# A change to a kernel

A Trainium2 kernel in raw Bass. Each change is traced through the code before it is run; then its result is given, and at the end why.

## The inputs

From the reference program:

~~~python
D_MODEL = 1024
BATCH = 1
SEQ = 512
DEPTH = 1
D_MIX = D_MODEL
CONV_CH = D_MIX // 2
CONV_GROUPS = 8
CONV_K = 3
ATT_HEADS = 8
ATT_W = D_MIX - CONV_CH
HEAD_DIM = ATT_W // ATT_HEADS
Q_BLOCK = 128
PROJ_COLS = 3 * CONV_CH + 3 * ATT_W + ATT_HEADS
PEER_HEADS = 8
N_KEYS = 128
N_EXPERTS = N_KEYS * N_KEYS
PEER_TOPK = 16
D_KEY = 256
TOKEN_CHUNK = 128
EPS = 1e-6
kernel_name = "hymba_conv_fox_peer_adaln_block"
_drawn_inputs = setup_inputs
def setup_inputs(seed: int = 0) -> dict:
    key = jax.random.key(seed)
    ks = jax.random.split(key, 17)
    nrm = jax.random.normal
    f32 = jnp.float32
    return {
        "x": nrm(ks[0], (BATCH, SEQ, D_MODEL), f32),
        "c": nrm(ks[1], (BATCH, D_MODEL), f32),
        "w_ada": nrm(ks[2], (DEPTH, D_MODEL, 6 * D_MODEL), f32) * (0.5 * D_MODEL ** -0.5),
        "b_ada": 0.01 * nrm(ks[3], (DEPTH, 6 * D_MODEL), f32),
        "norm1_g": 1.0 + 0.02 * nrm(ks[4], (DEPTH, D_MODEL), f32),
        "w_in": nrm(ks[5], (DEPTH, D_MODEL, PROJ_COLS), f32) * D_MODEL ** -0.5,
        "b_fgate": jax.random.uniform(ks[6], (DEPTH, ATT_HEADS), f32, 1.0, 4.0),
        "conv_w": nrm(ks[7], (DEPTH, CONV_K, CONV_CH), f32) * CONV_K ** -0.5,
        "q_norm_g": 1.0 + 0.02 * nrm(ks[8], (DEPTH, HEAD_DIM), f32),
        "k_norm_g": 1.0 + 0.02 * nrm(ks[9], (DEPTH, HEAD_DIM), f32),
        "w_out": nrm(ks[10], (DEPTH, D_MIX, D_MODEL), f32) * D_MIX ** -0.5,
        "norm2_g": 1.0 + 0.02 * nrm(ks[11], (DEPTH, D_MODEL), f32),
        "w_peer_q": nrm(ks[12], (DEPTH, D_MODEL, PEER_HEADS * D_KEY), f32) * D_MODEL ** -0.5,
        "sub_keys_1": nrm(ks[13], (DEPTH, N_KEYS, D_KEY // 2), f32) * (D_KEY // 2) ** -0.5,
        "sub_keys_2": nrm(ks[14], (DEPTH, N_KEYS, D_KEY // 2), f32) * (D_KEY // 2) ** -0.5,
        "expert_u": nrm(ks[15], (DEPTH, N_EXPERTS, D_MODEL), f32) * D_MODEL ** -0.5,
        "expert_v": nrm(ks[16], (DEPTH, N_EXPERTS, D_MODEL), f32) * 0.5,
    }
def setup_inputs(seed=0):
    import zlib
    import numpy as np
    out = dict(_drawn_inputs(seed))
    spreads = {}
    factors = {'b_ada': 3.659,
     'norm1_g': 4.715,
     'q_norm_g': 64.0,
     'k_norm_g': 64.0,
     'norm2_g': 39.632,
     'b_fgate': 16.799}
    for name, (base, spread) in spreads.items():
        noise = np.random.default_rng([zlib.crc32(name.encode()), seed]).standard_normal(out[name].shape)
        drawn = base * np.exp(spread * noise) if base else spread * noise
        out[name] = __import__('jax').numpy.asarray(drawn.astype(out[name].dtype))
    for name, factor in factors.items():
        out[name] = (out[name] * factor).astype(out[name].dtype)
    return out
~~~

## The kernel

This version passes the check below. Parts that the changes do not touch are left out, as marked.

~~~python
from contextlib import ExitStack
import concourse.bass as bass
from concourse import mybir
F32 = mybir.dt.float32
F32R = mybir.dt.float32r
BF16 = mybir.dt.bfloat16
U32 = mybir.dt.uint32
ALU = mybir.AluOpType
ACT = mybir.ActivationFunctionType
AX = mybir.AxisListType
P = 128
D = 1024
T = 512
DK = D // P
TT = T // P
HEADS = 8
HD = 64
CT = 4
TOPK = 16
NK = 128
PH = 8
EPS = 1e-6
LOWEST = -3.0e38
MASKED = -1.0e30
RING = 4
C_V, C_Q, C_CONV, C_OUT, C_PEER, C_U, C_E = 0, 4, 12, 24, 32, 48, 176
ADA = 48
# ... lines 28 to 34 left out
SM_C, SM_BADA, SM_G1, SM_G2, SM_CW, SM_GQ, SM_GK, SM_BF = 0, 8, 56, 64, 72, 84, 85, 86
SM_N = SM_BF + 1
def build(nc, x_t, small, w_fg, sub_keys, w_ada, w_front, out_t):
    gelu_dram = nc.dram_tensor("gelu_spill", (NK, P, T), F32).ap()
    gate_dram = nc.dram_tensor("gate_spill", (T // TOK_BLOCK, P, NK * TOK_BLOCK), F32).ap()
    with ExitStack() as ctx:
        def sb(name, shape, dt):
            return ctx.enter_context(nc.sbuf_tensor(name, shape, dt))
        def sem(name):
            return ctx.enter_context(nc.semaphore(name))
        raw = sb("raw", [P, RING, D], F32)
        whi = sb("whi", [P, RING, D], F32R)
        wlo = sb("wlo", [P, RING, D], F32R)
        xt = sb("xt", [P, DK, T], F32)
        ahi = sb("ahi", [P, DK, T], F32R)
        alo = sb("alo", [P, DK, T], F32R)
        sm = sb("sm", [P, SM_N], F32)
        mod = sb("mod", [P, ADA], F32)
# ... lines 53 to 58 stand in the diff
        ones = sb("ones", [P, P], F32)
        head_ones = sb("head_ones", [P, P], F32)
        iota_key = sb("iota_key", [P, NK], F32)
        iota_slot = sb("iota_slot", [P, TOPK], F32)
        maskb = sb("maskb", [P, P], BF16)
        stat = sb("stat", [P, 2, 4, TT], F32)
        area = (nc.sbuf_base + 31) // 32 * 32
        def at(name, kib, shape, dt):
            n = 4 if dt != BF16 else 2
            for d in shape[1:]:
                n *= d
# ... lines 70 to 76 stand in the diff
        fz = at("fz", 56, [HEADS, 6, T], F32)
        yhi = at("yhi", 0, [P, DK, T], F32R)
        ylo = at("ylo", 16, [P, DK, T], F32R)
        qn = at("qn", 32, [P, CT, T], F32)
        kn = at("kn", 40, [P, CT, T], F32)
        vt = at("vt", 48, [P, TT, T], F32)
        probs = [[at(f"probs{b}_{q}", 56 + 5 * b + q * (q + 1) / 4, [P, (q + 1) * P], F32) for q in range(TT)]
                 for b in range(2)]
        probs_t = [at(f"probs_t{k}", 66 + (0, 2, 3.5, 4.5)[k], [P, T - k * P], F32) for k in range(TT)]
        decay = at("decay", 71, [P, 2, T], F32)
        pick = at("pick", 75, [HEADS, HEADS * P], F32)
        zbuf = at("zbuf", 79, [P, T + 2], F32)
# ... lines 89 to 96 stand in the diff
        adasum2 = at("adasum2", 91.25, [P, D], F32)
        yconv = at("yconv", 95.25, [P, T], F32)
        cgate = at("cgate", 97.25, [P, T], F32)
        taps = at("taps", 99.25, [P, T], F32)
        pq = at("pq", 64, [P, 2, T], F32)
        scores = at("scores", 22, [P, TT, 2 * PH * NK], F32)
# ... lines 103 to 131 left out
        ps = ctx.enter_context(nc.psum_tensor("ps", [P, 8, 512], F32))
        raw_loaded = [sem(f"raw_loaded{s}") for s in range(RING)]
        hi_ready = sem("hi_ready")
        lo_ready = sem("lo_ready")
        chunk_used = sem("chunk_used")
        small_in = sem("small_in")
        x_in = sem("x_in")
        wfg_in = sem("wfg_in")
        keys_in = sem("keys_in")
        consts = sem("consts")
        exp_c = sem("exp_c")
        silu_ready = sem("silu_ready")
        ada1_in = [sem(f"ada1_in{k}") for k in range(DK)]
        ada1_summed = sem("ada1_summed")
        ada1_done = sem("ada1_done")
        ada2_in = [sem(f"ada2_in{k}") for k in range(ADA_RING)]
        ada2_used = sem("ada2_used")
# ... lines 149 to 158 stand in the diff
        wfg_hi_ready = sem("wfg_hi_ready")
        wfg_lo_ready = sem("wfg_lo_ready")
        v_taken = sem("v_taken")
        fg_done = sem("fg_done")
        fg_neg = sem("fg_neg")
        fg_ln = sem("fg_ln")
# ... lines 165 to 172 stand in the diff
        logits_done = sem("logits_done")
        logits_taken = sem("logits_taken")
        max_ready = sem("max_ready")
        exp_ready = sem("exp_ready")
        probs_ready = sem("probs_ready")
        pt_done = sem("pt_done")
# ... lines 179 to 212 left out
        def sh(part, k):
            return mod[:, part * DK + k:part * DK + k + 1]
        before, twice = 2, (2, 5)
        def step_chunks(h):
            first = before + h + sum(h > k for k in twice)
            return [first] + ([first + 1] if h in twice else [])
# ... lines 219 to 222 left out
        def group_gates(s, half):
            t0 = s % GROUP * TOK_GROUP + half * 4
            return gblock[:, s // GROUP, :].rearrange("p (i t) -> p t i", t=TOK_BLOCK)[:, t0:t0 + 4, :]
        def group_sums(part, half):
            both = ps[:, 2 * half:2 * half + 2, :].rearrange("p b (t n) -> p (b t) n", n=2 * NK)
            return both[:, :, part * NK:(part + 1) * NK]
        block = ctx.enter_context(nc.Block())
        @block.sync
        def _(sp):
            def load(c, slot, lo_before):
                if lo_before is not None:
                    sp.wait_ge(lo_ready, lo_before)
                sp.dma_start(raw[:, slot, :], w_front[c]).then_inc(raw_loaded[slot], 16)
            def load_front(c):
                load(c, c % RING, c - RING + 1 if c >= RING else None)
            sp.dma_start(sm[:, :], small).then_inc(small_in, 16)
# ... lines 239 to 250 stand in the diff
                load_front(c)
            sp.wait_ge(qk_ready, 2 * CT)
            def ada_load(a):
                if a >= ADA_RING:
                    sp.wait_ge(ada2_used, a - ADA_RING + 1)
                sp.dma_start(ada2[:, a % ADA_RING, :], ada_rows(a % DK, 2 + a // DK)).then_inc(ada2_in[a % ADA_RING], 16)
            for h in range(HEADS):
                ada_load(4 * h)
                ada_load(4 * h + 1)
                for n in step_chunks(h):
                    load_front(C_CONV + n + RING)
                ada_load(4 * h + 2)
                ada_load(4 * h + 3)
            for c in range(C_OUT + RING, C_U + 7):
                load_front(c)
            def u_step(e, q, s):
                load(C_U + 7 + e, (s + 3) % RING, C_U + 4 + e)
                sp.wait_ge(gelu_done, e + 3)
                sp.dma_start(gelu_dram[e], gout[:, s, :]).then_inc(gelu_stored[s], 16)
            def gate_store(b, buf):
                sp.wait_ge(scat_added, 8 * b + 10)
                sp.dma_start(gate_dram[b], gblock[:, buf, :]).then_inc(gate_stored[buf], 16)
            with sp.Fori(0, U_B // RING) as i:
                for s in range(RING):
                    u_step(i * RING + s, i, s)
            with sp.Fori(0, (U_C - U_B) // B_BODY) as i:
# ... lines 277 to 280 left out
            def gin_load(e, s):
                sp.dma_start(gin[:, s, :], gelu_dram[e]).then_inc(gin_in[s], 16)
            def gate_load(g, buf):
                sp.dma_start(gates[:, buf, :, :],
                             gate_dram.rearrange("b p n -> p b n")[:, :, bass.ts(g, GROUP * TOK_BLOCK)])\
                  .then_inc(gate_in[buf], 16)
            for b in range(2):
                sp.wait_ge(gate_stored[b], 16 * (T // TOK_BLOCK // 2 + 1))
            for b in range(2):
                gate_load(b, b)
            for s in range(RING):
                sp.wait_ge(gelu_stored[s], 32)
# ... lines 293 to 295 left out
            for s in range(RING):
                sp.wait_ge(gelu_stored[s], 16 * (NK // RING + 1))
            def v_step(e, s, chunk=True, ahead=True, group=None):
                if chunk:
                    load(C_E + 7 + e, (s + 3) % RING, C_E + 4 + e)
                if group is not None:
                    sp.wait_ge(prod_ready, e)
                    gate_load(group, (s // GROUP + 1) % 2)
                if ahead:
                    sp.wait_ge(prod_ready, e + 1)
# ... lines 306 to 308 left out
            with sp.Fori(1, NK // 8 - 1) as i:
# ... lines 310 to 314 left out
            for j in range(DK):
                sp.wait_ge(out_ready, j + 1)
                sp.dma_start(out_t[j * P:(j + 1) * P, :], xt[:, j, :]).then_inc(stored, 16)
            sp.wait_ge(stored, 16 * DK)
        @block.gpsimd
        def _(pool):
            g = nc.gpsimd
            g.memset(ones[:, :], 1.0).then_inc(consts, 1)
# ... lines 323 to 338 left out
            for b in range(P // HD):
                part = slice(b * HD, (b + 1) * HD)
                pool.wait_ge(consts, 11 + b)
                g.memset(head_ones[part, part], 1.0).then_inc(consts, 1)
            def lo_part(c, s):
                pool.wait_ge(hi_ready, c + 1)
                g.tensor_tensor(wlo[:, s, :], raw[:, s, :], whi[:, s, :].bitcast(F32), ALU.subtract)\
# ... lines 346 to 356 left out
        def _(act):
            a = nc.scalar
            def split(c, slot, loads, used):
                act.wait_ge(raw_loaded[slot], 16 * loads)
                if used is not None:
                    act.wait_ge(chunk_used, used)
                a.activation(whi[:, slot, :], raw[:, slot, :], ACT.Copy).then_inc(hi_ready, 1)
            def split_front(c):
                split(c, c % RING, c // RING + 1, c - RING + 1 if c >= RING else None)
            act.sem_inc(gelu_done, 2)
            act.sem_inc(scat_added, 2)
            for s in range(RING):
                act.sem_inc(gelu_stored[s], 16)
            for b in range(2):
# ... lines 371 to 398 stand in the diff
                a.activation(vt[:, t, :], ps[:, t, :], ACT.Copy).then_inc(v_taken, 1)
            act.wait_ge(fg_neg, 1)
            a.activation(fz[:, 3, :], fz[:, 2, :], ACT.Exp).then_inc(fg_ln, 1)
# ... lines 402 to 409 stand in the diff
                if i >= 2:
                    act.wait_ge(qss_ready, i - 1)
                a.activation(sq[:, i % 2, :], ps[:, i % 3, :], ACT.Square).then_inc(qsq_ready, 1)
                if i >= 1:
                    head_root(i - 1)
# ... lines 415 to 427 left out
            split_front(C_CONV + 3)
            head_root(2 * CT - 1)
            act.wait_ge(qk_ready, 2 * CT)
            conv_part(0)
            split_front(C_CONV + 4)
            decay_take(0)
            for h in range(HEADS + 1):
                if h < HEADS:
                    split_front(C_CONV + step_chunks(h)[0] + 3)
# ... lines 437 to 442 left out
                if h < HEADS:
                    act.wait_ge(max_ready, h + 1)
                    for q in range(TT):
                        pr = probs[h % 2][q]
                        a.activation(pr[:, :], pr[:, :], ACT.Exp, bias=stat[:, h % 2, 1, q:q + 1],
# ... lines 448 to 452 left out
                if h < HEADS:
                    for n in step_chunks(h)[1:]:
                        split_front(C_CONV + n + 3)
                        conv_part(n)
                if h + 1 < HEADS:
                    decay_take(h + 1)
# ... lines 459 to 467 stand in the diff
                if c >= 2:
                    act.wait_ge(scores_done, c - 1)
                a.activation(pq[:, c % 2, :], ps[:, c % 2, :], ACT.Copy).then_inc(pq_taken, 1)
            def u_step(e, q, s):
                split(None, (s + 3) % RING, q + (C_U // RING + 1 + (s >= 1)), e + C_U)
# ... lines 473 to 485 left out
            def take_scatter(g, s):
                for half in range(2):
                    act.wait_ge(scat_done, g * 2 + (half + 5))
                    a.activation(group_gates(s, half), group_sums(0, half), ACT.Copy).then_inc(scat_hi_taken, 1)
# ... lines 490 to 510 left out
            with act.Fori(0, NK // RING - 1) as i:
                for s in range(RING):
                    v_step(i * RING + s, i, s)
            for s in range(RING):
                e = NK - RING + s
                v_step(e, e // RING, s, chunk=e + 3 < NK, ahead=e + 2 < NK)
# ... lines 517 to 522 stand in the diff
            v.reciprocal(silu[:, 2, :], silu[:, 1, :])
# ... lines 524 to 552 stand in the diff
                else:
                    ins = v.scalar_tensor_tensor(total, tile, silu[:, 0, k:k + 1], total, ALU.mult, ALU.add)
                if ready is not None:
                    ins.then_inc(ready, 1)
# ... lines 557 to 582 stand in the diff
            v.tensor_scalar(fz[:, 0, :], ps[0:HEADS, 5, :], sm[0:HEADS, SM_BF:SM_BF + 1], None, ALU.add)
            dve.drain()
            v.tensor_scalar(fz[:, 1, :], fz[:, 0, :], -1.0, None, ALU.mult)
            v.tensor_scalar(fz[:, 5, :], fz[:, 0, :], 0.0, None, ALU.min)
            dve.drain()
            v.tensor_tensor(fz[:, 2, :], fz[:, 0, :], fz[:, 1, :], ALU.min).then_inc(fg_neg, 1)
            dve.wait_ge(fg_ln, 2)
            v.tensor_tensor(fz[:, 0, :], fz[:, 4, :], fz[:, 5, :], ALU.subtract)
            v.memset(fz[:, 1, :], 1.0)
            dve.drain()
# ... lines 593 to 601 stand in the diff
            def conv_part(n):
                i = n // 3
                if n % 3 == 1:
                    dve.wait_ge(cgate_ready, i + 1)
                    dve.wait_ge(chunk_used, C_CONV + n + 1)
                    v.tensor_tensor(zbuf[:, 2:T + 2], ps[:, conv_bank(n), :], cgate[:, :], ALU.mult).then_inc(z_ready, 1)
                    dve.drain()
                    w = [sm[:, SM_CW + 3 * i + k:SM_CW + 3 * i + k + 1] for k in range(3)]
                    v.tensor_scalar(taps[:, :], zbuf[:, 0:T], w[0], None, ALU.mult)
                    for k in (1, 2):
                        dve.drain()
                        v.scalar_tensor_tensor(taps[:, :], zbuf[:, k:T + k], w[k], taps[:, :], ALU.mult, ALU.add)
                    dve.drain()
                elif n % 3 == 2:
                    dve.wait_ge(chunk_used, C_CONV + n + 1)
                    v.tensor_tensor(yconv[:, :], ps[:, n % 2, :], taps[:, :], ALU.mult).then_inc(yconv_ready, 1)
                    dve.wait_ge(yconv_hi, i + 1)
                    v.tensor_tensor(ylo[:, i, :], yconv[:, :], yhi[:, i, :].bitcast(F32), ALU.subtract)\
                     .then_inc(yconv_lo, 1)
            def ada_late(tiles):
                for a in tiles:
                    if a % DK == 0 and a >= DK:
                        dve.wait_ge(adasum_done, a // DK)
                    dve.wait_ge(ada2_in[a % ADA_RING], 16 * (a // ADA_RING + 1))
                    dve.drain()
                    ada_term(adasum2[:, :], a % DK, ada2[:, a % ADA_RING, :], ada2_used)
            conv_part(1)
            for h in range(HEADS + 1):
                if h < HEADS:
# ... lines 631 to 634 left out
                    for q in range(TT):
                        n = (q + 1) * P
                        dve.wait_ge(logits_done, 4 * h + q + 1)
                        v.tensor_tensor_reduce(out=probs[b][q][:, :], in0=ps[:, 2 + q % 2, 0:n], in1=decay[:, b, 0:n],
                                               scale=1.0, scalar=LOWEST, op0=ALU.add, op1=ALU.max,
                                               accum_out=stat[:, b, 0, q:q + 1]).then_inc(logits_taken, 1)
                    dve.drain()
                    v.tensor_scalar(stat[:, b, 1, :], stat[:, b, 0, :], -1.0, None, ALU.mult).then_inc(max_ready, 1)
                    dve.wait_ge(exp_ready, 4 * h + 4)
                    v.reciprocal(stat[:, b, 3, :], stat[:, b, 2, :])
                    dve.drain()
                    for q in range(TT):
                        last = v.tensor_scalar(probs[b][q][:, :], probs[b][q][:, :], stat[:, b, 3, q:q + 1], None,
                                               ALU.mult)
                    last.then_inc(probs_ready, 1)
                    conv_part(step_chunks(h)[0])
                    ada_late(range(4 * h, 4 * h + 2))
                if h >= 2 and h % 2 == 0:
                    k = CT + h // 2 - 1
                    dve.wait_ge(att_hi, h // 2)
                    v.tensor_tensor(ylo[:, k, :], ps[:, 6, :], yhi[:, k, :].bitcast(F32), ALU.subtract)\
                     .then_inc(att_lo, 1)
                if h < HEADS:
                    for n in step_chunks(h)[1:]:
                        conv_part(n)
                    ada_late(range(4 * h + 2, 4 * h + 4))
# ... lines 661 to 678 stand in the diff
                dve.wait_ge(scores_done, c + 1)
                v.tensor_copy(scores[:, :, c * NK:(c + 1) * NK],
                              ps[:, 2 + c % 2, :].rearrange("p (t n) -> p t n", n=NK)).then_inc(scores_taken, 1)
            dve.drain()
            values = top_v[:, :, :].rearrange("p (h s) a -> p h s a", s=2)
            index_f = top_if[:, :, :].rearrange("p (h s) a -> p h s a", s=2)
            with dve.Fori(0, TT) as t:
                v.tensor_copy(sc_a[:, :, :].rearrange("p c n -> p (c n)"), scores[:, t, :])
                dve.drain()
                for c in range(2 * PH):
                    v.max(top_v[:, c, 0:8], sc_a[:, c, :])
                dve.drain()
# ... lines 691 to 693 left out
                dve.drain()
                for c in range(2 * PH):
                    v.max(top_v[:, c, 8:16], sc_b[:, c, :])
                dve.drain()
                for c in range(2 * PH):
                    v.max_index(top_i[:, c, 8:16], top_v[:, c, 8:16], sc_b[:, c, :])
                v.tensor_tensor(cand[:, :, :].rearrange("p h (a b) -> p h a b", b=TOPK),
                                values[:, :, 0, :].unsqueeze(3).to_broadcast([P, PH, TOPK, TOPK]),
                                values[:, :, 1, :].unsqueeze(2).to_broadcast([P, PH, TOPK, TOPK]), ALU.add)
                dve.drain()
# ... lines 704 to 706 left out
                dve.drain()
# ... lines 708 to 710 left out
                dve.drain()
                for h in range(PH):
                    v.max(best[:, h, 8:16], cand_b[:, h, :])
                dve.drain()
                for h in range(PH):
                    v.max_index(pos[:, h * TOPK + 8:(h + 1) * TOPK], best[:, h, 8:16], cand_b[:, h, :])
                v.tensor_tensor(picked[:, 2, bass.ts(t, P)].rearrange("p (h a) -> p h a", a=TOPK), best[:, :, :],
                                best[:, :, 0:1].to_broadcast([P, PH, TOPK]), ALU.subtract)
                dve.drain()
                v.tensor_scalar(pos_ab[:, 0, :], pos[:, :], 4, None, ALU.logical_shift_right)
                v.tensor_scalar(pos_ab[:, 1, :], pos[:, :], TOPK - 1, None, ALU.bitwise_and)
                dve.drain()
                v.tensor_copy(pos_f[:, :, :], pos_ab[:, :, :])
                dve.drain()
# ... lines 725 to 727 left out
                dve.drain()
                for k in range(2):
                    wide = hit[k][:, :, :].rearrange("p (h s) a -> p h s a", s=TOPK)
                    v.tensor_tensor(wide, wide,
                                    index_f[:, :, k, :].unsqueeze(2).to_broadcast([P, PH, TOPK, TOPK]), ALU.mult)
                dve.drain()
                for k in range(2):
                    v.tensor_reduce(picked[:, k, bass.ts(t, P)], hit[k][:, :, :], AX.X, ALU.add)
                dve.drain()
# ... lines 737 to 739 left out
            v.tensor_reduce(esum[:, 0, :], grouped, AX.X, ALU.add)
            dve.drain()
            v.reciprocal(esum[:, 1, :], esum[:, 0, :])
            dve.drain()
            v.tensor_tensor(grouped, grouped, esum[:, 1, :].unsqueeze(2).to_broadcast([P, TT * PH, TOPK]),
                            ALU.mult).then_inc(gates_ready, 1)
# ... lines 746 to 749 left out
            v.tensor_tensor(gate_lo[:, :], ps[:, 2, :], gate_hi[:, :].bitcast(F32), ALU.subtract)\
             .then_inc(slots_taken, 1)
            dve.drain()
            body_tokens = B_BODY * TOK_GROUP
            def take_tokens(i):
                dve.drain()
# ... lines 756 to 759 left out
                dve.drain()
            def make_onehots(g, s):
# ... lines 762 to 769 left out
                dve.drain()
                by_token = same.rearrange("p n t -> p t n")
                v.tensor_tensor(o[:, :, NK:2 * NK], by_token, hi, ALU.mult)
                v.tensor_tensor(o[:, :, 2 * NK:3 * NK], by_token, lo, ALU.mult).then_inc(onehot_ready, 1)
            def add_lo(g, s):
                for half in range(2):
                    dve.wait_ge(scat_hi_taken, g * 2 + (half + 1))
                    v.tensor_tensor(group_gates(s, half), group_gates(s, half), group_sums(1, half), ALU.add)\
# ... lines 778 to 793 left out
            def make_prod(e, q, s):
# ... lines 795 to 798 left out
                v.tensor_tensor(prod[:, s % 2, :].rearrange("p (b t) -> p b t", t=TOK_BLOCK),
                                gin[:, s % RING, :].rearrange("p (b t) -> p b t", t=TOK_BLOCK),
                                gates[:, s // GROUP, :, t0:t0 + TOK_BLOCK], ALU.mult).then_inc(prod_ready, 1)
# ... lines 802 to 804 left out
            def prod_lo(e, s):
                dve.wait_ge(phi_ready, e + 1)
                v.tensor_tensor(plo[:, s % RING, :], prod[:, s % 2, :], phi[:, s % RING, :].bitcast(F32),
                                ALU.subtract).then_inc(plo_ready, 1)
# ... lines 809 to 824 left out
            for j in range(DK):
                dve.wait_ge(out_done, j + 1)
                v.scalar_tensor_tensor(xt[:, j, :], ps[:, j, :], sh(5, j), xt[:, j, :], ALU.mult, ALU.add)\
                 .then_inc(out_ready, 1)
        @block.tensor
        def _(pe):
            mm = nc.tensor.matmul
            pe.sem_inc(scat_done, 4)
            def column(k):
                return slice(k * P, (k + 1) * P)
            def product(out, pairs):
                for n, ((shi, slo), (mhi, mlo)) in enumerate(pairs):
                    mm(out, shi, mhi, start=n == 0, stop=False)
                    mm(out, shi, mlo, start=False, stop=False)
                    last = mm(out, slo, mhi, start=False, stop=n == len(pairs) - 1)
                return last
            def weights(slot, k):
                return whi[:, slot, column(k)], wlo[:, slot, column(k)]
            def project(c, out, hi, lo):
# ... lines 844 to 861 stand in the diff
                    k = 2 * (c - C_V) + half
                    wh, wl = (w[:, c % RING, half * T:(half + 1) * T] for w in (whi, wlo))
                    pe.wait_ge(alo_ready, k + 1)
                    for t in range(TT):
                        first, final = k == 0, k == DK - 1
                        mm(ps[:, t, :], ahi[:, k, column(t)], wh, start=first, stop=False)
# ... lines 868 to 873 stand in the diff
            def head_squares(i):
                pe.wait_ge(qsq_ready, i + 1)
                mm(ps[:, 3 + i % 2, :], head_ones[:, :], sq[:, i % 2, :], start=True, stop=True)\
                    .then_inc(qss_ready, 1)
            for i in range(2 * CT):
                if i < 3:
                    pe.wait_ge(v_taken, i + 1)
                else:
                    pe.wait_ge(qk_ready, i - 2)
                project(C_Q + i, ps[:, i % 3, :], ahi, alo)
# ... lines 884 to 887 left out
            def decay_row(h):
                if h >= 1:
                    pe.wait_ge(logits_taken, 4 * h)
                mm(ps[:, 3, :], pick[:, column(h)], neg_f[:, :], start=True, stop=True).then_inc(decay_done, 1)
            def logits(h, q):
                n, half = (q + 1) * P, slice(h % 2 * HD, (h % 2 + 1) * HD)
# ... lines 894 to 897 left out
                mm(ps[:, 2 + q % 2, 0:n], qn[half, h // 2, column(q)], kn[half, h // 2, 0:n], start=True, stop=False)
                mm(ps[:, 2 + q % 2, column(q)], identb[:, :], maskb[:, :], start=False, stop=True)\
                    .then_inc(logits_done, 1)
            def probs_transposed(h, k):
# ... lines 902 to 904 left out
                for q in range(k, TT):
                    last = nc.tensor.transpose(ps[:, 4 + k % 2, column(q)], probs[h % 2][q][:, column(k)], ident[:, :])
                last.then_inc(pt_done, 1)
            def weighted_values(h):
                half = slice(h % 2 * HD, (h % 2 + 1) * HD)
# ... lines 910 to 912 left out
                for k in range(TT):
                    last = mm(ps[half, 6, k * P:T], vt[:, k, h * HD:(h + 1) * HD], probs_t[k][:, :],
                              start=k == 0, stop=k == TT - 1)
                last.then_inc(pv_done, 1)
            def conv_chunk(n):
                if n >= before + 2:
                    pe.wait_ge(*conv_taken(n - 2))
                project(C_CONV + n, ps[:, conv_bank(n), :], ahi, alo)
# ... lines 921 to 924 left out
            pe.wait_ge(qk_ready, 2 * CT)
            pe.wait_ge(consts, 15)
            decay_row(0)
            for h in range(HEADS + 1):
                for pair in range(2):
# ... lines 930 to 932 left out
                    if h == 1 and pair == 0:
                        for n in range(before):
                            pe.wait_ge(*conv_taken(n))
                    if h >= 1:
                        probs_transposed(h - 1, 2 * pair)
# ... lines 938 to 944 stand in the diff
                    weighted_values(h - 1)
                if h < HEADS:
                    for n in step_chunks(h)[1:]:
                        conv_chunk(n)
                    if h + 1 < HEADS:
                        decay_row(h + 1)
            pe.wait_ge(yconv_lo, CT)
            pe.wait_ge(att_lo, CT)
            for j in range(DK):
                if j >= 2:
# ... lines 955 to 962 stand in the diff
                if c >= 2:
                    pe.wait_ge(scores_taken, c - 1)
                for t in range(TT):
                    last = mm(ps[:, 2 + c % 2, column(t)], pq[:, c % 2, column(t)], keys[:, c % 2, :],
                              start=True, stop=True)
                last.then_inc(scores_done, 1)
            pe.wait_ge(keys_in, 16)
            for c in range(2 * PH):
                if c == 0:
                    pe.wait_ge(alo_ready, 2 * DK)
                if c >= 2:
                    pe.wait_ge(pq_taken, c - 1)
                project(C_PEER + c, ps[:, c % 2, :], ahi, alo)
# ... lines 976 to 982 stand in the diff
                product(ps[:, 6 + s % 2, :], [(weights(s % RING, k), (ahi[:, k, :], alo[:, k, :])) for k in range(DK)])\
                    .then_inc(chunk_used, 1)
            def scatter(g, s):
                pe.wait_ge(onehot_ready, g + 1)
                for k in range(TOK_GROUP):
# ... lines 988 to 990 left out
                    last = mm(ps[:, k // 2, k % 2 * 2 * NK:(k % 2 + 1) * 2 * NK], o[:, 0:NK], o[:, NK:3 * NK],
                              start=True, stop=True)
                    if k % 4 == 3:
                        last.then_inc(scat_done, 1)
# ... lines 995 to 997 left out
            for e in range(U_A2, U_B):
                u_tile(e, e)
                if e == U_A2:
                    pe.wait_ge(gates_ready, 1)
                    for k in range(3):
                        for t in range(TT):
                            last = nc.tensor.transpose(ps[:, k, column(t)], picked[:, k, column(t)], ident[:, :])
                    last.then_inc(slots_done, 1)
# ... lines 1006 to 1013 left out
            def v_tile(e, s, first=False, final=False):
                pe.wait_ge(plo_ready, e + 1)
                pe.wait_ge(lo_ready, e + (C_E + 1))
                slot = s % RING
                for j in range(DK):
                    wh, wl = weights(slot, j)
                    if first and j == 6:
                        pe.wait_ge(gelu_done, NK + 2)
                    mm(ps[:, j, :], wh, phi[:, slot, :], start=first, stop=False)
                    mm(ps[:, j, :], wh, plo[:, slot, :], start=False, stop=False)
                    last = mm(ps[:, j, :], wl, phi[:, slot, :], start=False, stop=final)
                    if final:
                        last.then_inc(out_done, 1)
                if not final:
                    last.then_inc(chunk_used, 1)
            pe.wait_ge(scat_added, 2 + 2 * (U_C - U_B))
            for e in range(RING):
                v_tile(e, e, first=e == 0)
# ... lines 1032 to 1036 left out
def kernel(x, c, w_ada, b_ada, norm1_g, w_in, b_fgate, conv_w, q_norm_g, k_norm_g,
# ... lines 1038 to 1041 left out
    def tiles(w):
        n = w.shape[1] // P
        return w.reshape(DK, P, n, P).transpose(2, 1, 0, 3).reshape(n, P, D)
    def features(w):
        return w.reshape(-1, P).T
    half = CT * P
    w_in = w_in[0]
    parts = [w_in[:, i * half:(i + 1) * half] for i in range(6)]
    gate_b, gate_c, gate_h = (tiles(w) for w in parts[:3])
    conv = np.stack([gate_c, gate_h, gate_b], axis=1).reshape(3 * CT, P, D)
    values = parts[5].reshape(CT, 2, P, half).transpose(0, 2, 1, 3).reshape(CT, P, D)
    u = expert_u[0].reshape(NK, P, DK, P).transpose(0, 3, 2, 1).reshape(NK, P, D)
    stream = np.concatenate([values, tiles(parts[3]), tiles(parts[4]), conv, tiles(w_out[0]),
                             tiles(w_peer_q[0]), u, expert_v[0].reshape(NK, P, D)])
    small = np.concatenate([
        features(c[0]), features(b_ada[0]), features(norm1_g[0]), features(norm2_g[0]),
        conv_w[0].reshape(3, CT, P).transpose(2, 1, 0).reshape(P, 3 * CT),
        np.tile(q_norm_g[0], P // HD)[:, None], np.tile(k_norm_g[0], P // HD)[:, None],
        np.pad(b_fgate[0], (0, P - HEADS))[:, None]], axis=1)
    arrays = {
        "x_t": x[0].T.reshape(DK, P, T).transpose(1, 0, 2),
        "small": small,
        "w_fg": tiles(np.pad(w_in[:, 6 * half:], ((0, 0), (0, P - HEADS))))[0],
        "sub_keys": np.stack([sub_keys_1[0].T, sub_keys_2[0].T], axis=1),
        "w_ada": w_ada[0],
# ... lines 1067 to 1070 left out
    aps = [nc.dram_tensor(n, a.shape, F32, kind="ExternalInput").ap() for n, a in arrays.items()]
    out_t = nc.dram_tensor("out_t", (D, T), F32, kind="ExternalOutput").ap()
    build(nc, *aps, out_t)
    r = run_bass_kernel_spmd(nc, [arrays], core_ids=[0])
    return np.ascontiguousarray(r.results[0]["out_t"].T).reshape(1, T, D)
~~~

## The check

Each version is built for the chip and then run in the instruction-level simulator with its race detector on. The run must end, and the outputs must be finite and agree with the reference within bounds. A version can fail by a data race, a semaphore race, a deadlock, NaN or inf, wrong values, a read of memory that it has not written, or a refusal by the build. The simulator fills memory that was never written with NaN and refuses most reads of bytes that still belong to an earlier tile. The race detector takes semaphore waits and drains, with what follows from them, as order. Queue order serves between TensorE's matmuls and transposes, except in the row-tile case below; on another engine it does not order a compute instruction's write after an earlier compute instruction's read, whatever the distance. It also counts as data races, when nothing orders them, two engines on one PSUM bank and 32-partition quadrant, reads included; two matmuls from different row tiles of one tiling mode into one bank and quadrant; and two Pool instructions in which different Q7 cores both read or both write the same 16 partitions, the cores being counted from each operand's start partition. A wait on an engine's compute instruction covers its earlier compute instructions. Most reads of SBUF or PSUM bytes last written under another tensor's name are refused, padding included.

## Change 1, to the kernel above

~~~diff
--- before.py
+++ after.py
@@ -53,6 +53,7 @@
         gs = sb("gs", [P, 2, DK], F32)
         silu = sb("silu", [P, 3, DK], F32)
         gqs = sb("gqs", [P, 1], F32)
+        eps = sb("eps", [P, 1], F32)
         keys = sb("keys", [P, 2, NK], F32)
         ident = sb("ident", [P, P], F32)
         identb = sb("identb", [P, P], BF16)
@@ -70,7 +71,7 @@
             assert area + kib * 1024 + n <= nc.sbuf_usable_end, (name, area, kib, n, nc.sbuf_usable_end)
             return nc.alloc_sbuf_tensor_at(name, shape, dt, offset=int(area + kib * 1024))
         ada1 = at("ada1", 0, [P, 2 * DK, D], F32)
-        adasum1 = at("adasum1", 66, [P, 2, D], F32)
+        adasum1 = at("adasum1", 66, [P, 2, 2, D // 2], F32)
         wfg = at("wfg", 60, [P, D], F32)
         wfg_hi = at("wfg_hi", 0, [P, D], F32R)
         wfg_lo = at("wfg_lo", 4, [P, D], F32R)
@@ -89,8 +90,7 @@
         neg_f = at("neg_f", 81.25, [HEADS, T], F32)
         sq = at("sq", 85.25, [P, 2, T], F32)
         sqsum = at("sqsum", 89.25, [P, T], F32)
-        var = at("var", 91.25, [P, T], F32)
-        ivar = at("ivar", 93.25, [P, T], F32)
+        std = at("std", 91.25, [P, 2, T], F32)
         rstd = at("rstd", 95.25, [P, T], F32)
         hraw = at("hraw", 97.25, [P, 2, T], F32)
         ada2 = at("ada2", 83.25, [P, ADA_RING, D], F32)
@@ -149,10 +149,11 @@
         adasum_done = sem("adasum_done")
         mod_ready = sem("mod_ready")
         sq_ready = sem("sq_ready")
+        sq_summed = sem("sq_summed")
         sq_added = sem("sq_added")
         ss_ready = sem("ss_ready")
-        ivar_ready = sem("ivar_ready")
-        rstd_ready = sem("rstd_ready")
+        eps_ready = sem("eps_ready")
+        std_ready = sem("std_ready")
         hraw_ready = sem("hraw_ready")
         ahi_ready = sem("ahi_ready")
         alo_ready = sem("alo_ready")
@@ -165,8 +166,7 @@
         neg_f_ready = sem("neg_f_ready")
         qsq_ready = sem("qsq_ready")
         qss_ready = sem("qss_ready")
-        qivar_ready = sem("qivar_ready")
-        qrstd_ready = sem("qrstd_ready")
+        qstd_ready = sem("qstd_ready")
         qk_ready = sem("qk_ready")
         decay_done = sem("decay_done")
         decay_ready = sem("decay_ready")
@@ -239,12 +239,14 @@
             sp.dma_start(xt[:, :, :], x_t).then_inc(x_in, 16)
             def ada_rows(k, part):
                 return w_ada[k * P:(k + 1) * P, part * D:(part + 1) * D]
-            for k in range(DK):
-                for part in range(2):
-                    sp.dma_start(ada1[:, 2 * k + part, :], ada_rows(k, part)).then_inc(ada1_in[k], 16)
-            for c in range(RING):
-                load_front(c)
-            sp.wait_ge(ada1_summed, 1)
+            for half in range(2):
+                for k in range(DK):
+                    rows = w_ada[k * P:(k + 1) * P, 0:2 * D].rearrange("p (s c) -> p s c", s=2)
+                    sp.dma_start(ada1[:, half * DK + k, :].rearrange("p (s c) -> p s c", s=2),
+                                 rows[:, :, half * D // 2:(half + 1) * D // 2]).then_inc(ada1_in[k], 16)
+                load_front(2 * half)
+                load_front(2 * half + 1)
+            sp.wait_ge(ada1_summed, 2)
             sp.dma_start(wfg[:, :], w_fg).then_inc(wfg_in, 16)
             sp.dma_start(keys[:, :, :], sub_keys).then_inc(keys_in, 16)
             for c in range(RING, C_CONV + before + RING):
@@ -371,28 +373,31 @@
                 act.sem_inc(gate_stored[b], 16)
             act.wait_ge(small_in, 16)
             a.activation(silu[:, 0, :], sm[:, SM_C:SM_C + DK], ACT.Exp, scale=-1.0).then_inc(exp_c, 1)
-            def square(n, k):
-                if n >= 2:
-                    act.wait_ge(sq_added, n - 1)
-                a.activation(sq[:, n % 2, :], xt[:, k, :], ACT.Square).then_inc(sq_ready, 1)
-            def norm_root(n):
-                act.wait_ge(ivar_ready, n)
-                a.activation(rstd[:, :], ivar[:, :], ACT.Sqrt).then_inc(rstd_ready, 1)
-            def modulated_hi(n, part):
-                for k in range(DK):
-                    act.wait_ge(hraw_ready, n * DK + k + 1)
-                    a.activation(ahi[:, k, :], hraw[:, k % 2, :], ACT.Identity, bias=sh(part, k))\
-                     .then_inc(ahi_ready, 1)
+            def square(slot, k):
+                a.activation(sq[:, slot, :], xt[:, k, :], ACT.Square).then_inc(sq_ready, 1)
+            def norm_root(n, bank):
+                act.wait_ge(ss_ready, n + 1)
+                a.activation(std[:, 0, :], ps[:, bank, :], ACT.Sqrt, bias=eps[:, :], scale=1.0 / D)\
+                 .then_inc(std_ready, 1)
+            def modulated_hi(n, k, part):
+                act.wait_ge(hraw_ready, n * DK + k + 1)
+                a.activation(ahi[:, k, :], hraw[:, k % 2, :], ACT.Identity, bias=sh(part, k)).then_inc(ahi_ready, 1)
             act.wait_ge(x_in, 16)
             for k in range(DK):
-                square(k, k)
-            norm_root(1)
-            for c in range(RING - 1):
-                split_front(c)
-            modulated_hi(0, 0)
+                if k >= 2:
+                    act.wait_ge(sq_summed, k - 1)
+                square(k % 2, k)
+            act.wait_ge(eps_ready, 1)
+            norm_root(0, 6)
+            split_front(0)
+            split_front(1)
+            for k in range(DK):
+                if k >= DK // 2 and k % 2 == 0:
+                    split_front(k // 2)
+                modulated_hi(0, k, 0)
             act.wait_ge(wfg_in, 16)
             a.activation(wfg_hi[:, :], wfg[:, :], ACT.Copy).then_inc(wfg_hi_ready, 1)
-            for c in range(C_V, C_Q):
+            for c in range(C_V + 1, C_Q):
                 split_front(c + 3)
             act.wait_ge(chunk_used, C_Q)
             for t in range(TT):
@@ -402,8 +407,11 @@
             act.wait_ge(fg_ln, 1)
             a.activation(fz[:, 4, :], fz[:, 3, :], ACT.Ln, bias=1.0).then_inc(fg_ln, 1)
             def head_root(i):
-                act.wait_ge(qivar_ready, i + 1)
-                a.activation(rstd[:, :], ivar[:, :], ACT.Sqrt).then_inc(qrstd_ready, 1)
+                act.wait_ge(qss_ready, i + 1)
+                if i >= 2:
+                    act.wait_ge(qk_ready, i - 1)
+                a.activation(std[:, i % 2, :], ps[:, 3 + i % 2, :], ACT.Sqrt, bias=eps[:, :], scale=1.0 / HD)\
+                 .then_inc(qstd_ready, 1)
             for i in range(2 * CT):
                 split_front(C_Q + i + 3)
                 act.wait_ge(chunk_used, C_Q + i + 1)
@@ -459,9 +467,12 @@
             for j in range(DK):
                 split_front(C_OUT + j + 3)
                 act.wait_ge(x_updated, j + 1)
-                square(DK + j, j)
-            norm_root(2)
-            modulated_hi(1, 3)
+                if j >= 2:
+                    act.wait_ge(sq_added, j - 1)
+                square(j % 2, j)
+            norm_root(1, 2)
+            for k in range(DK):
+                modulated_hi(1, k, 3)
             for c in range(2 * PH):
                 split_front(C_PEER + c + 3)
                 act.wait_ge(chunk_used, C_PEER + c + 1)
@@ -517,6 +528,7 @@
         @block.vector
         def _(dve):
             v = nc.vector
+            v.memset(eps[:, :], EPS).then_inc(eps_ready, 1)
             dve.wait_ge(exp_c, 1)
             v.tensor_scalar_add(silu[:, 1, :], silu[:, 0, :], 1.0)
             dve.drain()
@@ -524,29 +536,31 @@
             v.tensor_scalar(gqs[:, :], sm[:, SM_GQ:SM_GQ + 1], float(HD) ** -0.5, None, ALU.mult)
             dve.drain()
             v.tensor_tensor(silu[:, 0, :], sm[:, SM_C:SM_C + DK], silu[:, 2, :], ALU.mult).then_inc(silu_ready, 1)
-            def add_square(n, k):
-                dve.wait_ge(sq_ready, n + 1)
+            def add_square(k):
+                dve.wait_ge(sq_ready, DK + k + 1)
                 if k == 0:
-                    v.tensor_copy(sqsum[:, :], sq[:, n % 2, :]).then_inc(sq_added, 1)
+                    v.tensor_copy(sqsum[:, :], sq[:, 0, :]).then_inc(sq_added, 1)
                 else:
                     dve.drain()
-                    v.tensor_tensor(sqsum[:, :], sqsum[:, :], sq[:, n % 2, :], ALU.add).then_inc(sq_added, 1)
-            def inverse_variance(src, n, ready):
-                v.tensor_scalar(var[:, :], src, 1.0 / n, EPS, ALU.mult, ALU.add)
-                dve.drain()
-                v.reciprocal(ivar[:, :], var[:, :]).then_inc(ready, 1)
-            def modulated(n, part):
-                for k in range(DK + 1):
-                    if k < DK:
-                        if k >= 2:
-                            dve.wait_ge(alo_ready, n * DK + k - 1)
-                        v.scalar_tensor_tensor(hraw[:, k % 2, :], xt[:, k, :], gs[:, n, k:k + 1], rstd[:, :],
-                                               ALU.mult, ALU.mult).then_inc(hraw_ready, 1)
-                    if k >= 1:
-                        dve.wait_ge(ahi_ready, n * DK + k)
-                        v.scalar_tensor_tensor(alo[:, k - 1, :], hraw[:, (k - 1) % 2, :], sh(part, k - 1),
-                                               ahi[:, k - 1, :].bitcast(F32), ALU.add, ALU.subtract)\
-                         .then_inc(alo_ready, 1)
+                    v.tensor_tensor(sqsum[:, :], sqsum[:, :], sq[:, k % 2, :], ALU.add).then_inc(sq_added, 1)
+            def norm_reciprocal(n):
+                dve.wait_ge(std_ready, n + 1)
+                v.reciprocal(rstd[:, :], std[:, 0, :])
+            def make_hraw(n, k):
+                if k >= 2:
+                    dve.wait_ge(alo_ready, n * DK + k - 1)
+                v.scalar_tensor_tensor(hraw[:, k % 2, :], xt[:, k, :], gs[:, n, k:k + 1], rstd[:, :],
+                                       ALU.mult, ALU.mult).then_inc(hraw_ready, 1)
+            def make_alo(n, k, part):
+                dve.wait_ge(ahi_ready, n * DK + k + 1)
+                v.scalar_tensor_tensor(alo[:, k, :], hraw[:, k % 2, :], sh(part, k), ahi[:, k, :].bitcast(F32),
+                                       ALU.add, ALU.subtract).then_inc(alo_ready, 1)
+            def modulated(n, part, first, beyond):
+                for k in range(first, beyond + 1):
+                    if k < beyond:
+                        make_hraw(n, k)
+                    if k > first:
+                        make_alo(n, k - 1, part)
             def ada_term(total, k, tile, ready):
                 if k == 0:
                     ins = v.tensor_scalar(total, tile, silu[:, 0, 0:1], None, ALU.mult)
@@ -557,26 +571,33 @@
             def take_mod(first, n):
                 v.tensor_tensor(mod[:, first:first + n], ps[:, 7, first:first + n],
                                 sm[:, SM_BADA + first:SM_BADA + first + n], ALU.add).then_inc(mod_ready, 1)
-            def gain(n, part, column):
-                v.scalar_tensor_tensor(gs[:, n, :], mod[:, part * DK:(part + 1) * DK], 1.0,
-                                       sm[:, column:column + DK], ALU.add, ALU.mult)
+            def first_ada(half, k):
+                dve.wait_ge(ada1_in[k], 16 * (half + 1))
+                dve.drain()
+                ada_term(adasum1[:, half, :, :].rearrange("p s c -> p (s c)"), k, ada1[:, half * DK + k, :],
+                         ada1_summed if k == DK - 1 else None)
+            def first_mod(half):
+                def columns(x):
+                    return x.rearrange("p (s k) -> p s k", s=2)[:, :, half * DK // 2:(half + 1) * DK // 2]
+                dve.wait_ge(ada1_done, half + 1)
+                v.tensor_tensor(columns(mod[:, 0:2 * DK]), columns(ps[:, 7, 0:2 * DK]),
+                                columns(sm[:, SM_BADA:SM_BADA + 2 * DK]), ALU.add).then_inc(mod_ready, 1)
+                dve.drain()
+                k0 = half * DK // 2
+                v.scalar_tensor_tensor(gs[:, 0, k0:k0 + DK // 2], mod[:, DK + k0:DK + k0 + DK // 2], 1.0,
+                                       sm[:, SM_G1 + k0:SM_G1 + k0 + DK // 2], ALU.add, ALU.mult)
+                dve.drain()
             for k in range(DK):
-                add_square(k, k)
-            dve.wait_ge(ss_ready, 1)
-            inverse_variance(ps[:, 6, :], D, ivar_ready)
-            for k in range(DK):
-                dve.wait_ge(ada1_in[k], 32)
-                dve.drain()
-                for part in range(2):
-                    ada_term(adasum1[:, part, :], k, ada1[:, 2 * k + part, :],
-                             ada1_summed if k == DK - 1 and part else None)
-            dve.wait_ge(ada1_done, 1)
-            take_mod(0, 2 * DK)
-            dve.drain()
-            gain(0, 1, SM_G1)
-            dve.drain()
-            dve.wait_ge(rstd_ready, 1)
-            modulated(0, 0)
+                first_ada(0, k)
+            norm_reciprocal(0)
+            first_mod(0)
+            modulated(0, 0, 0, 2)
+            first_ada(1, 0)
+            modulated(0, 0, 2, DK // 2)
+            for k in range(1, DK):
+                first_ada(1, k)
+            first_mod(1)
+            modulated(0, 0, DK // 2, DK)
             dve.wait_ge(wfg_hi_ready, 1)
             v.tensor_tensor(wfg_lo[:, :], wfg[:, :], wfg_hi[:, :].bitcast(F32), ALU.subtract).then_inc(wfg_lo_ready, 1)
             dve.wait_ge(fg_done, 1)
@@ -593,9 +614,9 @@
             v.tensor_tensor_scan(neg_f[:, :], fz[:, 1, :], fz[:, 0, :], 0.0, ALU.mult, ALU.add)\
              .then_inc(neg_f_ready, 1)
             for i in range(2 * CT):
-                dve.wait_ge(qss_ready, i + 1)
-                inverse_variance(ps[:, 3 + i % 2, :], HD, qivar_ready)
-                dve.wait_ge(qrstd_ready, i + 1)
+                dve.wait_ge(qstd_ready, i + 1)
+                v.reciprocal(rstd[:, :], std[:, i % 2, :])
+                dve.drain()
                 dst, g1 = (qn, gqs[:, :]) if i < CT else (kn, sm[:, SM_GK:SM_GK + 1])
                 v.scalar_tensor_tensor(dst[:, i % CT, :], ps[:, i % 3, :], g1, rstd[:, :],
                                        ALU.mult, ALU.mult).then_inc(qk_ready, 1)
@@ -661,18 +682,18 @@
             dve.wait_ge(adasum_done, 3)
             take_mod(2 * DK, 3 * DK)
             dve.drain()
-            gain(1, 4, SM_G2)
+            v.scalar_tensor_tensor(gs[:, 1, :], mod[:, 4 * DK:5 * DK], 1.0, sm[:, SM_G2:SM_G2 + DK],
+                                   ALU.add, ALU.mult)
             for j in range(DK):
                 dve.wait_ge(chunk_used, C_OUT + j + 1)
                 v.scalar_tensor_tensor(xt[:, j, :], ps[:, j % 2, :], sh(2, j), xt[:, j, :], ALU.mult, ALU.add)\
                  .then_inc(x_updated, 1)
                 if j >= 1:
-                    add_square(DK + j - 1, j - 1)
-            add_square(2 * DK - 1, DK - 1)
-            dve.wait_ge(ss_ready, 2)
-            inverse_variance(ps[:, 2, :], D, ivar_ready)
-            dve.wait_ge(rstd_ready, 2)
-            modulated(1, 3)
+                    add_square(j - 1)
+            add_square(DK - 1)
+            norm_reciprocal(1)
+            dve.drain()
+            modulated(1, 3, 0, DK)
             dve.wait_ge(adasum_done, 4)
             take_mod(5 * DK, DK)
             for c in range(2 * PH):
@@ -844,18 +865,24 @@
                 pe.wait_ge(lo_ready, c + 1)
                 product(out, [(weights(c % RING, k), (hi[:, k, :], lo[:, k, :])) for k in range(DK)])\
                     .then_inc(chunk_used, 1)
-            def modulation(total, part):
-                for k in range(DK):
-                    n = part * DK + k
+            def modulation(total, first):
+                for k in range(total.shape[-1] // P):
+                    n = first + k
                     last = mm(ps[:, 7, n:n + 1], total[:, column(k)], ones[:, 0:1], start=True, stop=True)
                 return last
+            def first_modulation(half):
+                pe.wait_ge(ada1_summed, half + 1)
+                for part in range(2):
+                    last = modulation(adasum1[:, half, part, :], part * DK + half * DK // 2)
+                last.then_inc(ada1_done, 1)
             pe.wait_ge(consts, 13)
-            pe.wait_ge(sq_added, DK)
-            mm(ps[:, 6, :], ones[:, :], sqsum[:, :], start=True, stop=True).then_inc(ss_ready, 1)
-            pe.wait_ge(ada1_summed, 1)
-            for part in range(2):
-                last = modulation(adasum1[:, part, :], part)
-            last.then_inc(ada1_done, 1)
+            for k in range(DK):
+                pe.wait_ge(sq_ready, k + 1)
+                last = mm(ps[:, 6, :], ones[:, :], sq[:, k % 2, :], start=k == 0, stop=k == DK - 1)
+                last.then_inc(sq_summed, 1)
+            pe.wait_ge(sq_summed, DK)
+            pe.sem_inc(ss_ready, 1)
+            first_modulation(0)
             for c in range(C_V, C_Q):
                 pe.wait_ge(lo_ready, c + 1)
                 for half in range(2):
@@ -868,6 +895,8 @@
                         mm(ps[:, t, :], ahi[:, k, column(t)], wl, start=False, stop=False)
                         last = mm(ps[:, t, :], alo[:, k, column(t)], wh, start=False, stop=final)
                 last.then_inc(chunk_used, 1)
+                if c == C_V + 1:
+                    first_modulation(1)
             pe.wait_ge(wfg_lo_ready, 1)
             product(ps[:, 5, :], [((wfg_hi[:, column(k)], wfg_lo[:, column(k)]), (ahi[:, k, :], alo[:, k, :]))
                                   for k in range(DK)]).then_inc(fg_done, 1)
@@ -938,7 +967,7 @@
                         probs_transposed(h - 1, 2 * pair + 1)
                 if h in (2, 4, 6):
                     pe.wait_ge(ada2_used, 4 * h)
-                    modulation(adasum2, 1 + h // 2).then_inc(adasum_done, 1)
+                    modulation(adasum2, (1 + h // 2) * DK).then_inc(adasum_done, 1)
                 if h < HEADS:
                     conv_chunk(step_chunks(h)[0])
                 if h >= 1:
@@ -955,8 +984,8 @@
                     pe.wait_ge(x_updated, j - 1)
                 project(C_OUT + j, ps[:, j % 2, :], yhi, ylo)
             pe.wait_ge(ada2_used, ADA_LATE)
-            modulation(adasum2, 5).then_inc(adasum_done, 1)
-            pe.wait_ge(sq_added, 2 * DK)
+            modulation(adasum2, 5 * DK).then_inc(adasum_done, 1)
+            pe.wait_ge(sq_added, DK)
             mm(ps[:, 2, :], ones[:, :], sqsum[:, :], start=True, stop=True).then_inc(ss_ready, 1)
             def key_scores(c):
                 pe.wait_ge(pq_taken, c + 1)
@@ -976,7 +1005,7 @@
                 if c >= 1:
                     key_scores(c - 1)
             key_scores(2 * PH - 1)
-            pe.wait_ge(mod_ready, 3)
+            pe.wait_ge(mod_ready, 4)
             def u_tile(e, s):
                 pe.wait_ge(gelu_done, e + 1)
                 pe.wait_ge(lo_ready, e + (C_U + 1))
~~~

### Trace

**Step 1. The hunks in order.**
- A tensor `eps` [P,1] is added.
- `adasum1` becomes [P,2,2,512] at 66 KiB. It keeps its 8 KiB.
- `var` and `ivar` (91.25, 93.25) become `std` [P,2,T], the same 4 KiB.
- Semaphores `sq_summed`, `eps_ready`, `std_ready` and `qstd_ready` replace the four `ivar`/`rstd` ones.
- SP loads `w_ada` in two column halves. Each half sends one DMA per k to `ada1_in[k]`, with chunks 0,1 and 2,3 between. It then waits `ada1_summed` 2.
- ACT: squares wait on `sq_summed`, the root reads PSUM into `std`, and the splits are interleaved with `modulated_hi`.
- ACT: `head_root` reads banks 3/4 into `std[:, i % 2]`. The second norm uses bank 2.
- DVE: `eps` memset, `norm_reciprocal`, `first_ada`, `first_mod`, and split `modulated`.
- DVE head loop: a reciprocal into `rstd`, a drain, then the product.
- DVE second norm: `gs` inline, `add_square(k)`, reciprocal, drain.
- PE: eight accumulating matmuls in bank 6, and `first_modulation` twice in bank 7. `modulation` takes a first column, `sq_added` is awaited at DK, and `mod_ready` at 4.

**Step 2. `eps`.** `v.memset(eps[:, :], EPS).then_inc(eps_ready, 1)` writes all 128 partitions, and ACT waits `eps_ready` 1 before `norm_root(0, 6)`. The later `head_root` readers follow on the same engine. A [P,1] bias with an immediate scale is a legal ACTIVATE, and ACT may read PSUM.

**Step 3. First square sum.** At k=0 and k=1 slots 0 and 1 are free. At k=2 ACT waits `sq_summed` 1, so matmul 0 has read slot 0. At k=7 it waits 6, so matmul 5 has read slot 1. PE waits `sq_ready` k+1 and opens bank 6 with `start=k == 0`. Could `pe.sem_inc(ss_ready, 1)` fire early, being a sequencer operation? `pe.wait_ge(sq_summed, DK)` stands before it and is met only by matmul completions, so it cannot.

**Step 4. Modulation halves.** `first_ada(0, k)` ends in `ada1_summed` 1. PE writes bank 7 columns 0-3 and 8-11, then raises `ada1_done` 1. `first_mod(0)` reads exactly those columns. PE's second visit waits `ada1_summed` 2, which DVE raises after `first_mod(0)`, so bank 7 is not shared at one time. Columns 4-7 and 12-15 follow under `ada1_done` 2.

Could the halves deadlock? PE chunk 0 needs `alo_ready` 1,2 and chunk 1 needs 3,4. DVE makes those four before it finishes `first_ada(1, 7)`. ACT has split chunks 0 and 1 first. Chunks 2 and 3 are split at k=4 and k=6, before PE needs them. No cycle appears.

**Step 5. The loads behind `first_ada`.** SP issues `...then_inc(ada1_in[k], 16)` for half 0, k=0..7, then chunks 0 and 1, then the same eight semaphores for half 1. What holds the second DMA on `ada1_in[0]` until the first has been awaited? `load_front(0)` and `load_front(1)` pass `None` as `lo_before`, so they wait for nothing. No other `sp.wait_ge` stands before `sp.wait_ge(ada1_summed, 2)`. All sixteen DMAs can be in flight.

DVE waits `dve.wait_ge(ada1_in[k], 16 * (half + 1))`. At half 0, k=0 the threshold is 16, while two DMAs can add up to 32 in all. The Trainium skill, DMA: Bandwidth & Descriptors, says completion is not FIFO per issuing engine. It also says two DMAs in flight on one semaphore can satisfy a wait before the first has landed, since early increments from the second fill the count. So 16 can be made of increments from the half 1 DMA together with, or instead of, those of the half 0 DMA.

The old wait was 32 with exactly two DMAs, so only both together could meet it. Two other printed streams space a semaphore's reuse: `raw_loaded[slot]` by `lo_ready`, and `ada2_in` by `ada2_used`. Here nothing spaces it. The wait at 16 can be met by different increments, for each of the eight k. The same defect leaves the read of `ada1[:, k, :]` unordered with its DMA.

**Step 6. `hraw`, `alo`, `rstd` in the first norm.** `norm_reciprocal(0)` writes `rstd`, and the drains in `first_mod(0)` precede the first product. `modulated(0, 0, 0, 2)` makes hraw 0,1 and alo 0,1. `make_hraw(0, 2)` waits `alo_ready` 1, and at k=4 the wait is 3. k=7 waits 6. Slot reuse closes there.

**Step 7. `rstd` in the head loop.** The DVE order is: wait `qstd_ready`, reciprocal into `rstd`, drain, then the product reading `rstd` with `qk_ready`. The next trip waits `qstd_ready` i+2 and writes `rstd` again. Does that wait imply product i has finished its read?

For i=2, reciprocal 3 needs `head_root(3)`, which waits `qk_ready` 2. That covers products 0 and 1 only. `head_root(3)` also follows the square of trip 4, whose `chunk_used` comes from `project(C_Q + 4)`, and PE waits `qk_ready` 2 for that. Product 2 needs `qk_ready` 3. None of the printed lines gives it, and no drain stands between product 2 and reciprocal 3. PE lines 884-887 are left out and are not guessed at.

The old writer was ACT, after `qivar_ready` from a DVE instruction behind the product, and that did order them. By the stated check, DVE queue order does not order a write after an earlier read, so this is a second finding, a data race met later.

**Step 8. `std` slots and PSUM in that loop.** `head_root(2)` rewrites slot 0 after `qk_ready` 1, and product 0 lies behind reciprocal 0 and a drain. Banks 3/4: PE rewrites bank 3 at i=2 after `qsq_ready` 3, which ACT raises behind `head_root(0)`. Both close.

**Step 9. Overlays.** `wfg` (60-64 KiB) and `wfg_hi` (0-4) lie on `ada1`. `ada1_summed` 2 covers every DVE read of `ada1`. `norm_root(1, 2)` writes `std` over `adasum2`; PE's `modulation(adasum2, 5 * DK)` precedes the matmul that raises `ss_ready` 2. Bank 2 is next written by `key_scores`, behind ACT's `pq_taken`.

**Step 10. Remaining counts.** `sq_added` now counts second-norm squares only, reaching 8 = DK, and at j=2 ACT waits 1. `mod_ready` gets 2 from `first_mod` and 2 from `take_mod`, which makes 4. `add_square(k)` waits `sq_ready` 9 to 16, matching the second eight squares.

**Step 11. Weighing.** Two faults stand. The shared `ada1_in[k]` is met in the first DVE loop and exists on every schedule, since SP never waits between the halves. The `rstd` overwrite comes only in the head loop. The semaphore is the cause of the earlier one, so the forecast is a semaphore race, with a data race as the next possibility.

Verdict before the run: it fails with a semaphore race (chance of passing: 4 in 100).

### Result

The version failed with a semaphore race.

~~~text
SemaphoreRace: DVE (I-1836) waits for semaphore $114 ada1_in0 >= 16, which can be met by SP (I-123) (incremented it to 16) and also by SP (I-133) (incremented it to 32): on hardware the wait may pass after either.
~~~

## Trying a fix

Step 5 found this fault: `ada1_in0` is `ada1_in[0]`, I-1836 is DVE's wait for 16 at half 0, and SP's I-123 and I-133 are likely the DMAs of half 0 and half 1. Step 7's unordered `rstd` overwrite is mended too.

~~~diff
--- before.py
+++ after.py
@@ -242,4 +242,6 @@
             for half in range(2):
                 for k in range(DK):
+                    if half:
+                        sp.wait_ge(ada1_in[k], 16)
                     rows = w_ada[k * P:(k + 1) * P, 0:2 * D].rearrange("p (s c) -> p s c", s=2)
                     sp.dma_start(ada1[:, half * DK + k, :].rearrange("p (s c) -> p s c", s=2),
@@ -616,4 +618,5 @@
             for i in range(2 * CT):
                 dve.wait_ge(qstd_ready, i + 1)
+                dve.drain()
                 v.reciprocal(rstd[:, :], std[:, i % 2, :])
                 dve.drain()
~~~

With SP waiting for 16 on `ada1_in[k]` before half 1's DMA, that DMA's increments come after those that DVE's first wait counts, on all eight semaphores. SP waits only for its own earlier loads, so no cycle arises, and the total stays 32. The added drain puts product i's read of `rstd` before reciprocal i+1. No semaphore or space is added. The remaining risk is a further ordering fault in the head loop or the second norm, or a numeric one. Chance of passing: 85 in 100.

The patched version passed the check.

The run confirms that the patch removes the reported race and that the check finds nothing behind it; the patched version was not run on a chip. It cures the fault and keeps the two halves. It gives up an overlap: half 1's load on each k is issued only once half 0's on that k has landed. Separate semaphores per half in `ada1_in` would keep both in flight. No run tested the drain alone, so its need is not proven.

## Why change 1 failed

The deciding rule is that a wait must not be met by an increment ordered neither after the wait nor after the increments it counted. The Trainium skill, DMA: Bandwidth & Descriptors, gives the ground: each SDMA engine's +1 arrives on its own. The kernel before the change waited once for 32 with two DMAs, so only both together met it.

A chip could be harmed too: `ada_term` could read a tile not fully landed. The skill page reports such stale reads on trn2; for this kernel it is not run.

The trace in hindsight. Step 5 decided it, and it holds: no wait lies between the two halves, and 16 of a possible 32 can mix both DMAs.

Step 7 named a second fault: the reciprocal into `rstd` after the previous product's read. The first run stopped at the semaphore, so it does not settle this. The patched version puts `dve.drain()` between `dve.wait_ge(qstd_ready, i + 1)` and the reciprocal. Whether the loop without that drain would have been reported is not run, and lines 884-887, which that step left open, are not printed.

To carry over. When a change splits one batch of DMAs on a shared semaphore into stages awaited at rising counts, check that the second stage's increments are ordered after the wait on the first stage, or after the increments which that wait counts. An issuing engine that waits for the first stage before it issues the second gives that order; where nothing gives it, each stage needs its own semaphore.
